# A change to a kernel

A Trainium2 kernel in raw Bass. Each change is traced through the code before it is run; then its result is given, and at the end why.

## The inputs

From the reference program:

~~~python
D_MODEL = 1024
BATCH = 1
SEQ = 512
DEPTH = 1
CHUNK = 64
QBLK = 128
N_HEADS_A = 4
HEAD_DIM_A = 64
V_DIM_A = 2 * HEAD_DIM_A
ATTN_WIDTH = N_HEADS_A * V_DIM_A
CONV_WIDTH = D_MODEL // 2
CONV_K = 31
N_REL_BUCKETS = 32
REL_MAX_DIST = 128
N_GROUPS = 8
EXPERTS_PER_GROUP = 8
N_EXPERTS = N_GROUPS * EXPERTS_PER_GROUP
TOP_K = 2
D_EXPERT = D_MODEL // 2
MOE_BLK = 128
EPS = 1e-6
Q_COLS = N_HEADS_A * 2 * HEAD_DIM_A
K_COLS = N_HEADS_A * 2 * HEAD_DIM_A
V_COLS = ATTN_WIDTH
GLU_COLS = 2 * CONV_WIDTH
GATE_COLS = 2 * D_MODEL
IN_COLS = Q_COLS + K_COLS + V_COLS + GLU_COLS + GATE_COLS
kernel_name = "hybrid_diffattn_conformer_hmoe_block"
_drawn_inputs = setup_inputs
def setup_inputs(seed: int = 0) -> dict:
    key = jax.random.key(seed)
    ks = jax.random.split(key, 26)
    def nrm(k, shape, scale):
        return jax.random.normal(k, shape, jnp.float32) * scale
    L, D = DEPTH, D_MODEL
    return {
        "x": nrm(ks[0], (BATCH, SEQ, D), 1.0),
        "w_in": nrm(ks[1], (L, D, IN_COLS), D ** -0.5),
        "lambda_q1": nrm(ks[2], (L, HEAD_DIM_A), 0.1),
        "lambda_k1": nrm(ks[3], (L, HEAD_DIM_A), 0.1),
        "lambda_q2": nrm(ks[4], (L, HEAD_DIM_A), 0.1),
        "lambda_k2": nrm(ks[5], (L, HEAD_DIM_A), 0.1),
        "g_subln": 1.0 + nrm(ks[6], (L, V_DIM_A), 0.02),
        "rel_bias": nrm(ks[7], (N_REL_BUCKETS, N_HEADS_A), 0.2),
        "w_attn_up": nrm(ks[8], (L, ATTN_WIDTH, D), ATTN_WIDTH ** -0.5),
        "w_dw": nrm(ks[9], (L, CONV_K, CONV_WIDTH), CONV_K ** -0.5),
        "b_dw": nrm(ks[10], (L, CONV_WIDTH), 0.02),
        "g_conv_ln": 1.0 + nrm(ks[11], (L, CONV_WIDTH), 0.02),
        "b_conv_ln": nrm(ks[12], (L, CONV_WIDTH), 0.02),
        "w_conv_pw2": nrm(ks[13], (L, CONV_WIDTH, D), CONV_WIDTH ** -0.5),
        "b_conv_pw2": nrm(ks[14], (L, D), 0.02),
        "w_out": nrm(ks[15], (L, D, D), D ** -0.5),
        "g_mix": 1.0 + nrm(ks[16], (L, D), 0.02),
        "g_ffn": 1.0 + nrm(ks[17], (L, D), 0.02),
        "w_router_group": nrm(ks[18], (L, D, N_GROUPS), D ** -0.5),
        "b_router_group": nrm(ks[19], (L, N_GROUPS), 0.01),
        "w_router_expert": nrm(ks[20], (L, D, N_EXPERTS), D ** -0.5),
        "b_router_expert": nrm(ks[21], (L, N_EXPERTS), 0.01),
        "w_exp_gate": nrm(ks[22], (L, N_EXPERTS, D, D_EXPERT), D ** -0.5),
        "w_exp_up": nrm(ks[23], (L, N_EXPERTS, D, D_EXPERT), D ** -0.5),
        "w_exp_down": nrm(ks[24], (L, N_EXPERTS, D_EXPERT, D), D_EXPERT ** -0.5),
        "g_final": 1.0 + nrm(ks[25], (D,), 0.02),
    }
def setup_inputs(seed=0):
    import zlib
    import numpy as np
    out = dict(_drawn_inputs(seed))
    spreads = {}
    factors = {'g_subln': 10.534,
     'g_conv_ln': 13.082,
     'b_conv_ln': 13.62,
     'b_conv_pw2': 10.194,
     'b_router_group': 25.118,
     'b_router_expert': 30.363,
     'g_final': 7.924,
     'lambda_k2': 2.728,
     'g_ffn': 5.582}
    for name, (base, spread) in spreads.items():
        noise = np.random.default_rng([zlib.crc32(name.encode()), seed]).standard_normal(out[name].shape)
        drawn = base * np.exp(spread * noise) if base else spread * noise
        out[name] = __import__('jax').numpy.asarray(drawn.astype(out[name].dtype))
    for name, factor in factors.items():
        out[name] = (out[name] * factor).astype(out[name].dtype)
    return out
~~~

## The kernel

This version passes the check below. Parts that the changes do not touch are left out, as marked.

~~~python
import math
from contextlib import ExitStack
import numpy as np
import concourse.bass as bass
from concourse import mybir
F32 = mybir.dt.float32
I32 = mybir.dt.int32
U32 = mybir.dt.uint32
ALU = mybir.AluOpType
ACT = mybir.ActivationFunctionType
X = mybir.AxisListType.X
P = 128
SEQ, D = 512, 1024
T = SEQ // P
KD = D // P
CHUNK = 64
HEADS, HD, VD = 4, 64, 128
CW = 512
KC = CW // P
TAPS = 31
BUCKETS, MAX_DIST = 32, 128
GROUPS, EPG = 8, 8
NE = GROUPS * EPG
DE = 512
BLK = 64
AHEAD = 2
MAXB = 80
MINLOOP = 2 * SEQ // BLK - AHEAD
NW = 512
# ... lines 30 to 32 left out
FAR = 1.0e6
# ... lines 34 to 57 left out
    put("pos", np.tile(np.arange(BLK), (P, 1)))
    put("block", np.tile(np.arange(MAXB + 1), (P, 1)))
# ... lines 60 to 64 left out
    put("ahead_slot", np.tile(BLK * np.arange(AHEAD), (P, 1)))
# ... lines 66 to 102 left out
def block_kernel(nc, a, out):
    def ap(name):
        return a[name]
    y_dram = nc.dram_tensor("expert_rows", [4 * SEQ, D // 2], F32, kind="Internal").ap()
    bias_dram = nc.dram_tensor("bias_rows", [HEADS, 5 * P], F32, kind="Internal").ap()
    with ExitStack() as ctx:
        def sb(name, shape, dt=F32):
            return ctx.enter_context(nc.sbuf_tensor("sb_" + name, shape, dt))
        def ps(name, shape):
            return ctx.enter_context(nc.psum_tensor("ps_" + name, shape, F32))
        def sem(name):
            return ctx.enter_context(nc.semaphore(name))
# ... lines 115 to 133 left out
        def const(name, rows=P):
            at, w = CONST[name]
            return consts[0:rows, at:at + w]
# ... lines 137 to 150 left out
        onehot = scratch[:, 512:768].rearrange("p (t s) -> p t s", t=T)
# ... lines 152 to 156 left out
        y_sb = scratch[:, 2816:3840].rearrange("p (b s) -> p b s", b=2)
# ... lines 158 to 162 left out
        def temp(*shape, rows=P):
            n = math.prod(shape)
            place = next(s for s in spare if s[1] + n <= 2048)
            view = place[0][0:rows, place[1]:place[1] + n]
            place[1] += n
            if len(shape) == 2:
                view = view.rearrange("p (a b) -> p a b", b=shape[1])
            if len(shape) == 3:
                view = view.rearrange("p (a b c) -> p a b c", b=shape[1], c=shape[2])
            if len(shape) == 4:
                view = view.rearrange("p (a b c d) -> p a b c d", b=shape[1], c=shape[2], d=shape[3])
            return view
        at_row, ge = temp(2 * T, P), temp(2 * T, MAXB + 1)
        in_block, at_pos = temp(2 * T, MAXB), temp(2 * T, BLK)
        hot_e, hot_sum = temp(2, T, NE), temp(T, NE)
        logits, sel, rank = temp(T, GROUPS + NE), temp(T, GROUPS, EPG), temp(T, NE)
        g_e, hot_g, hot_1, hot_2, le = (temp(T, EPG) for _ in range(5))
        gbest, code, m1, m2, d_e, gden, eden = (temp(T) for _ in range(7))
# ... lines 181 to 186 stand in the diff
        ps_t = ps("aT", [P, 512])
        ps_o = ps("o", [P, 512])
        ps_oT = ps("oT", [P, P])
        ps_gu, ps_rows, ps_hTb = bank
        ps_actT = ps_t
        ps_y, ps_slots = ps_s[:, 0, :], ps_s[:, 1, :]
# ... lines 193 to 199 left out
        link_v = sem("link_v")
# ... lines 201 to 213 left out
        xc_ready, sq_ready = sem("xc_ready"), sem("sq_ready")
        ln_ready, u_ready = sem("ln_ready"), sem("u_ready")
        gate_ready, merged = sem("gate_ready"), sem("merged")
        x2_sq, x2_rms = sem("x2_sq"), sem("x2_rms")
# ... lines 218 to 224 stand in the diff
        place_free = sem("place_free")
        gu_used, down_used = sem("gu_used"), sem("down_used")
        hot_b, rows_done, rows_ready = sem("hot_b"), sem("rows_done"), sem("rows_ready")
# ... lines 228 to 235 stand in the diff
        col = [0]
        def cols(n):
            col[0] += n
            assert col[0] <= 512
# ... lines 240 to 246 left out
        wts = cols(2 * T)
        dest = cols(2 * T)
        small_i = sb("small_i", [P, MAXB], I32)
        count_i = sb("count_i", [1, 1], I32)
        slots = sb("slots", [P, MAXB])
        idx = sb("idx", [P, 2], U32)
        tick = sb("tick", [1, 3])
        onorm = sb("onorm", [P, 2, P])
        sq2 = sb("sq2", [P, 2, SEQ])
        ln = sb("ln", [P, SEQ])
# ... lines 257 to 262 left out
        }
        for j in range(4):
            at = OG + 2 * CW + j * NW
# ... lines 266 to 271 stand in the diff
            return bass.ds(6 * (b & 1) + i, n)
        def chunk(name):
            i = CHUNKS.index(name) % NRING
# ... lines 275 to 289 left out
        block = ctx.enter_context(nc.Block())
        @block.sync
        def _(sp):
            for t in range(T):
                sp.dma_start(x[:, t, :], ap("x")[0, t * P:(t + 1) * P, :]).then_inc(in_x[t], 16)
            sp.wait_ge(in_const, 16)
            sp.wait_ge(in_small, 16 * (len(VEC_ROWS) + 2))
            for n, name in enumerate(CHUNKS):
                if n >= NRING:
                    tile_ready(sp, *LAST_TILE[CHUNKS[n - NRING]])
                if name in ("up", "pw2"):
                    src = ap("w_attn_up" if name == "up" else "w_conv_pw2")[0].rearrange("(c p) n -> p c n", p=P)
                    sp.dma_start(chunk(name), src).then_inc(in_ring[n % NRING], 16)
                else:
                    sp.dma_start(chunk(name), chunk_src[name]).then_inc(in_ring[n % NRING], 16)
                if name == "q":
                    sp.dma_start(g_ffn[:, :], ap("g_ffn")[0].partition_broadcast(P)).then_inc(in_router, 16)
                    sp.dma_start(b_r[:, 0:GROUPS], ap("b_router_group")[0].partition_broadcast(P)).then_inc(in_router, 16)
                    sp.dma_start(b_r[:, GROUPS:], ap("b_router_expert")[0].partition_broadcast(P)).then_inc(in_router, 16)
# ... lines 309 to 315 left out
            def load_sixth(b, i, e):
# ... lines 317 to 323 left out
                sp.dma_start(dst, src).then_inc(in_w[i], 16)
            zero, one = slice(0, 1), slice(1, 2)
            sp.wait_ge(scores_done, STEPS)
            load_sixth(0, 4, zero)
            load_sixth(0, 5, zero)
            sp.wait_ge(merged, KD)
            load_sixth(0, 2, zero)
            load_sixth(0, 3, zero)
            tile_ready(sp, *LAST_TILE["up"])
            for i in (2, 3):
                sp.wait_ge(in_w[i], 16)
                load_sixth(1, i, one)
            tile_ready(sp, "out", 2 * T - 1)
            load_sixth(0, 0, zero)
            load_sixth(0, 1, zero)
# ... lines 339 to 345 stand in the diff
                e = sp.value_load(small_i[0:1, bass.ds(i, 1)], min_val=0, max_val=NE - 1)
                for sixth in range(6):
                    if sixth in (0, 2):
                        sp.wait_ge(gu_used, 2 * i + 1 + sixth // 2)
                    if sixth == 4:
                        sp.wait_ge(down_used, i + 1)
                    sp.wait_ge(in_w[sixth], 16 * i + 32)
# ... lines 353 to 359 stand in the diff
                    .then_inc(in_y[t], 16)
            for t in range(T):
                sp.wait_ge(fin_ready, t + 1)
                sp.dma_start(out[0, t * P:(t + 1) * P, :], x[:, t, :]).then_inc(out_done, 16)
            sp.wait_ge(out_done, 16 * T)
        @block.gpsimd
# ... lines 366 to 372 stand in the diff
            pool.wait_ge(bias_out, 16)
            for h in range(HEADS):
# ... lines 375 to 396 stand in the diff
            def link(ins):
                n_link[0] += 1
                ins.then_inc(link_s, 1)
                act_e.wait_ge(link_s, n_link[0])
# ... lines 401 to 416 left out
            act_e.activation(scratch[0:HEADS, 0:512], ps_s[0:HEADS, 0, :], ACT.Copy).then_inc(rb_ready, 1)
            act_e.activation(scratch[0:HEADS, 512:640], ps_s[0:HEADS, 1, 0:P], ACT.Copy).then_inc(rb_ready, 1)
# ... lines 419 to 433 left out
            for m in range(HEADS):
                tile_ready(act_e, "k", m)
                act_e.activation(kT[:, m, :], bank_of("k", m)[:, :], ACT.Copy).then_inc(copied("k", m), 1)
            for t in range(T):
                tile_ready(act_e, "v", t)
                act_e.activation(v_sb[:, t, :], bank_of("v", t)[:, :], ACT.Copy).then_inc(copied("v", t), 1)
# ... lines 440 to 446 left out
            def copy_aT(s):
# ... lines 448 to 451 left out
                act_e.activation(aT[:, s % 2, 0:n], ps_t[:, 0:n], ACT.Copy).then_inc(aT_ready, 1)
# ... lines 453 to 461 left out
            for s in range(STEPS + 2):
                if 1 <= s <= STEPS:
                    copy_aT(s - 1)
                if s < STEPS:
                    exps(s)
                    tile_ready(act_e, "gate", s)
                    act_e.activation(gates[:, s, :], bank_of("gate", s)[:, :], ACT.Copy).then_inc(copied("gate", s), 1)
# ... lines 469 to 497 left out
            for t in range(T):
                tile_ready(act_e, "hT", 2 * t + 1)
                act_e.activation(h2T(t)[:, 4:8, :], bank_of("hT", 2 * t + 1)[:, :].rearrange("p (c s) -> p c s", s=P),
                                 ACT.Copy).then_inc(copied("hT", 2 * t + 1), 1)
            act_e.wait_ge(g_exp_in, 1)
# ... lines 503 to 509 stand in the diff
                act_e.wait_ge(actT_done, b + 1)
# ... lines 511 to 521 stand in the diff
            for t in range(T):
                act_e.wait_ge(z_ready, t + 1)
                act_e.activation(h2[:, t, :], x[:, t, :], ACT.Square, scale=D ** -0.5,
                                 accum_out=ssq3[:, t:t + 1]).then_inc(z_sq, 1)
                act_e.wait_ge(z_sq, t + 1)
                act_e.activation(rms3[:, t:t + 1], ssq3[:, t:t + 1], ACT.Sqrt, bias=eps_col).then_inc(z_rms, 1)
        @block.vector
        def _(dve):
            n_link = [0]
            def link(ins):
                n_link[0] += 1
                ins.then_inc(link_v, 1)
                dve.wait_ge(link_v, n_link[0])
            dve.memset(small[:, 511:512], EPS).then_inc(eps_set, 1)
            def square_x(t):
                dve.wait_ge(in_x[t], 16)
                dve.tensor_tensor_reduce(out=xn[:, t, :], in0=x[:, t, :], in1=x[:, t, :], scale=1.0 / D, scalar=0.0,
                                         op0=ALU.mult, op1=ALU.add, accum_out=ssq[:, t:t + 1]).then_inc(x_sq, 1)
            def scale_x(t):
                dve.wait_ge(x_rms, t + 1)
                link(dve.reciprocal(rstd[:, t:t + 1], rms[:, t:t + 1]))
                dve.tensor_scalar(xn[:, t, :], x[:, t, :], rstd[:, t:t + 1], None, ALU.mult).then_inc(xn_ready, 1)
# ... lines 544 to 554 left out
            for c in range(1, KD, 2):
                tile_ready(dve, "xT", c)
                dve.tensor_scalar(hT[:, c, :], bank_of("xT", c)[:, :], vec[:, VEC["g_mix"] + c:VEC["g_mix"] + c + 1],
                                  None, ALU.mult).then_inc(copied("xT", c), 1)
# ... lines 559 to 627 left out
            for s in range(STEPS + 2):
# ... lines 629 to 638 left out
                if s == 10:
                    tile_out(dve, "var", 0)
                    link(dve.reciprocal(ln[:, :], ln[:, :]))
                    for c in range(KC):
                        dve.wait_ge(sq_ready, c + 1)
                        dve.tensor_tensor(conv[:, c, :], conv[:, c, :], ln[:, :], ALU.mult).then_inc(ln_ready, 1)
# ... lines 645 to 648 left out
            for m in range(KD):
                dve.wait_ge(gate_ready, 2 * m + 2)
                tile_ready(dve, "yc", m)
                dve.scalar_tensor_tensor(out=gates[:, m + KD, :], in0=bank_of("yc", m)[:, :],
                                         scalar=vec[:, VEC["b_pw2"] + m:VEC["b_pw2"] + m + 1],
                                         in1=gates[:, m + KD, :], op0=ALU.add, op1=ALU.mult).then_inc(copied("yc", m), 1)
# ... lines 655 to 659 left out
                dve.tensor_tensor(gates[:, m, :], gates[:, m, :], gates[:, m + KD, :], ALU.add).then_inc(merged, 1)
            for t in range(T):
                for half in range(2):
                    tile_ready(dve, "out", 2 * t + half)
                    xs = x[:, t, half * NW:(half + 1) * NW]
                    dve.tensor_tensor(xs, xs, bank_of("out", 2 * t + half)[:, :], ALU.add)\
                        .then_inc(copied("out", 2 * t + half), 1)
            dve.wait_ge(in_router, 16 * 5)
            for t in range(T):
                dve.wait_ge(x2_rms, t + 1)
                link(dve.reciprocal(rstd2[:, t:t + 1], rms2[:, t:t + 1]))
                dve.scalar_tensor_tensor(out=h2[:, t, :].rearrange("p (c q) -> p q c", c=KD),
                                         in0=x[:, t, :].rearrange("p (q c) -> p q c", c=KD), scalar=rstd2[:, t:t + 1],
                                         in1=g_ffn[:, :].rearrange("p (q c) -> p q c", c=KD),
                                         op0=ALU.mult, op1=ALU.mult).then_inc(h2_ready, 1)
# ... lines 675 to 678 left out
            NR = GROUPS + NE
            dve.wait_ge(logits_done, 1)
            lg = ps_s[:, 0, 0:T * NR].rearrange("p (t n) -> p t n", n=NR)
            link(dve.tensor_tensor(logits, lg, b_r[:, :].unsqueeze(1).to_broadcast([P, T, NR]), ALU.add))
            def over(v, n):
                return v.unsqueeze(2).to_broadcast([P, v.shape[1], n])
            def first_max(values, best, code, hot):
                link(dve.tensor_reduce(best, values, X, ALU.max))
                link(dve.tensor_tensor(hot, values, over(best, EPG), ALU.is_equal))
                link(dve.scalar_tensor_tensor(out=hot, in0=hot, scalar=-float(EPG), in1=lane8, op0=ALU.mult, op1=ALU.add))
                link(dve.tensor_reduce(code, hot, X, ALU.min))
                link(dve.tensor_tensor(hot, hot, over(code, EPG), ALU.is_equal))
            lane8 = const("lane8").unsqueeze(1).to_broadcast([P, T, EPG])
            first_max(logits[:, :, 0:GROUPS], gbest, code, hot_g)
            dve.tensor_tensor(g_e, logits[:, :, 0:GROUPS], over(gbest, EPG), ALU.subtract).then_inc(g_exp_in, 1)
            group_hot = hot_g.unsqueeze(3).to_broadcast([P, T, GROUPS, EPG])
            link(dve.tensor_tensor(sel, logits[:, :, GROUPS:].rearrange("p t (g j) -> p t g j", g=GROUPS), group_hot,
                                   ALU.mult))
            link(dve.tensor_reduce(le, sel.rearrange("p t g j -> p t j g"), X, ALU.add))
            first_max(le, m1, code, hot_1)
            link(dve.scalar_tensor_tensor(out=le, in0=hot_1, scalar=NEG, in1=le, op0=ALU.mult, op1=ALU.add))
            first_max(le, m2, code, hot_2)
            dve.tensor_tensor(d_e, m2, m1, ALU.subtract).then_inc(e_exp_in, 1)
            for k, hot in enumerate((hot_1, hot_2)):
# ... lines 703 to 767 stand in the diff
            dve.tensor_copy(hTb, ps_hTb[:, :].rearrange("p (c s) -> p c s", s=P)).then_inc(hTb_ready, 1)
# ... lines 769 to 784 stand in the diff
            yb = dense[:, 0:T * 2048].rearrange("p (t k d) -> p t k d", t=T, k=2)
            for t in range(T):
                dve.wait_ge(in_y[t], 16)
                for k in range(2):
                    ins = dve.scalar_tensor_tensor(out=x[:, t, :], in0=yb[:, t, k, :], scalar=wts[:, 2 * t + k:2 * t + k + 1],
                                                   in1=x[:, t, :], op0=ALU.mult, op1=ALU.add)
# ... lines 791 to 795 left out
            for t in range(T):
                dve.wait_ge(z_rms, t + 1)
                link(dve.reciprocal(rstd3[:, t:t + 1], rms3[:, t:t + 1]))
                dve.scalar_tensor_tensor(out=x[:, t, :], in0=x[:, t, :], scalar=rstd3[:, t:t + 1], in1=g_fin[:, :],
                                         op0=ALU.mult, op1=ALU.mult).then_inc(fin_ready, 1)
        @block.tensor
        def _(pe):
            mm = pe.matmul
# ... lines 804 to 808 left out
            def columns(kind, m, name, j, src):
# ... lines 810 to 812 left out
                for c in range(k):
                    last = mm(dst[:, :], w[:, c, j * P:(j + 1) * P], src[:, c, :], start=c == 0, stop=c == k - 1)
                last.then_inc(tile_done, 1)
# ... lines 816 to 819 left out
            for c in range(KC):
                last = pe.transpose(dst[:, P + 32 * c:P + 32 * c + TAPS], taps_row[:, c * P:(c + 1) * P],
                                    ident[0:TAPS, 0:TAPS])
            last.then_inc(tile_done, 1)
# ... lines 824 to 828 left out
            for c in range(KD):
                dst = open_tile("xT", c)
                for t in range(T):
                    last = pe.transpose(dst[:, t * P:(t + 1) * P], xn[:, t, c * P:(c + 1) * P], ident)
                last.then_inc(tile_done, 1)
            for c in range(KD):
                tile_out(pe, "xT", c)
            for kind, name in (("glu_b", "glu_b"), ("glu_a", "glu_a"), ("q", "q"), ("k", "k")):
# ... lines 837 to 839 left out
                if kind == "glu_b":
                    pe.wait_ge(in_strip, 16 * HEADS)
                    for h in range(HEADS):
                        dst = open_tile("strip", h)
                        mm(dst[:, :], const("flip"), strip[:, h, :], start=True, stop=True).then_inc(tile_done, 1)
            chunk_ready(pe, "v")
            for t in range(T):
                dst = open_tile("v", t)
                for c in range(KD):
                    last = mm(dst[:, :], hT[:, c, t * P:(t + 1) * P], chunk("v")[:, c, :], start=c == 0, stop=c == KD - 1)
                last.then_inc(tile_done, 1)
            def scores(s):
# ... lines 852 to 859 left out
                for m in range(2):
                    last = mm(ps_s[:, m, 0:n], qT[m * HD:(m + 1) * HD, h, i * P:(i + 1) * P],
                              kT[m * HD:(m + 1) * HD, h, 0:n], start=True, stop=True)
                last.then_inc(scores_done, 1)
            def transpose_a(s):
# ... lines 865 to 867 left out
                for j in range(s % T + 1):
                    last = pe.transpose(ps_t[:, j * P:(j + 1) * P], a_sb[:, s % 2, j * P:(j + 1) * P], ident)
                last.then_inc(aT_done, 1)
            def products(s):
# ... lines 872 to 875 left out
                for j in range(i + 1):
                    tile_out(pe, "v", j)
                    last = mm(ps_o[:, 0:P], aT[:, s % 2, j * P:(j + 1) * P],
# ... lines 879 to 885 left out
            for s in range(STEPS + 2):
# ... lines 887 to 893 left out
                if s == 5:
                    pe.wait_ge(conv_step, KC * TAPS)
                    dst = open_tile("mean", 0)
                    for c in range(KC):
                        last = mm(dst[:, :], const("ones"), conv[:, c, :], start=c == 0, stop=c == KC - 1)
                    last.then_inc(tile_done, 1)
                if s == 8:
                    dst = open_tile("var", 0)
                    for c in range(KC):
                        pe.wait_ge(sq_ready, c + 1)
                        last = mm(dst[:, :], const("ones"), sq2[:, c % 2, :], start=c == 0, stop=c == KC - 1)
                        if c < KC - 1:
                            last.then_inc(var_step, 1)
                    last.then_inc(tile_done, 1)
# ... lines 908 to 921 left out
            for t in range(T):
                for half in range(2):
                    dst = open_tile("out", 2 * t + half)
                    w = chunk(f"o{half}")
                    for c in range(KD):
                        last = mm(dst[:, :], gates[:, c, t * P:(t + 1) * P], w[:, c, :], start=c == 0, stop=c == KD - 1)
                    last.then_inc(tile_done, 1)
            pe.wait_ge(in_router, 16 * 5)
            NR = GROUPS + NE
            def router(t):
                tile_out(pe, "hT", 2 * t)
                tile_out(pe, "hT", 2 * t + 1)
                for c in range(KD):
                    last = mm(ps_s[:, 0, t * NR:(t + 1) * NR], h2T(t)[:, c, :], w_r[:, c, :], start=c == 0, stop=c == KD - 1)
                if t == T - 1:
                    last.then_inc(logits_done, 1)
            for t in range(T):
                pe.wait_ge(h2_ready, t + 1)
                for half in range(2):
                    dst = open_tile("hT", 2 * t + half)
                    for c in range(4):
                        last = pe.transpose(dst[:, c * P:(c + 1) * P], h2[:, t, (4 * half + c) * P:(4 * half + c + 1) * P], ident)
                    last.then_inc(tile_done, 1)
                if t:
                    router(t - 1)
            router(T - 1)
# ... lines 948 to 970 stand in the diff
                        last = mm(ps_rows[g * BLK:(g + 1) * BLK, :], onehot[:, t, :], h2[:, t, g * NW:(g + 1) * NW],
                                  start=t == 0, stop=t == T - 1)
                if tiles[-1] == T - 1:
                    last.then_inc(rows_done, 1)
            def transpose_rows():
# ... lines 976 to 982 stand in the diff
            transpose_rows()
            def block_products(b, parity):
                pe.wait_ge(hTb_ready, b + 1)
                for half in range(2):
                    pe.wait_ge(in_w[2 * half], 16 * b + 16)
                    pe.wait_ge(in_w[2 * half + 1], 16 * b + 16)
                    for c in range(4):
                        for g in range(2):
                            last = mm(ps_gu[g * BLK:(g + 1) * BLK, :].rearrange("p (a n) -> p a n", a=2),
                                      hTb[:, c, half * BLK:(half + 1) * BLK],
                                      weights[:, place(parity, 2 * half, 2), c, g * 256:(g + 1) * 256],
                                      start=half + c == 0, stop=half * c == 3)
                    last.then_inc(gu_used, 1)
                pe.wait_ge(hot_b, b + 2)
                gather(range(T - 1))
                pe.wait_ge(act_ready, b + 1)
                for c in range(2):
                    last = pe.transpose(ps_actT[:, c * P:(c + 1) * P], act[:, c * P:(c + 1) * P], ident)
                last.then_inc(actT_done, 1)
                gather([T - 1])
                pe.wait_ge(actT_ready, b + 1)
                for half in range(2):
                    pe.wait_ge(in_w[4 + half], 16 * b + 16)
                    for j in range(2):
                        for g in range(2):
                            last = mm(ps_y[g * BLK:(g + 1) * BLK, :], actT[:, j, half * BLK:(half + 1) * BLK],
                                      weights[:, place(parity, 4 + half), 2 * j + g, :],
                                      start=half + j == 0, stop=half * j == 1)
                    if half == 0:
                        pe.wait_ge(rows_ready, b + 2)
                        transpose_rows()
# ... lines 1014 to 1019 stand in the diff
                    block_products(2 * i + parity + AHEAD, parity)
            with pe.If((nblk & 1) > 0):
                block_products(nblk + (AHEAD - 1), 0)
_INS = ["x", "w_in", "lambda_q1", "lambda_k1", "lambda_q2", "lambda_k2", "g_subln", "rel_bias", "w_attn_up", "w_dw",
        "b_dw", "g_conv_ln", "b_conv_ln", "w_conv_pw2", "b_conv_pw2", "w_out", "g_mix", "g_ffn", "w_router_group",
        "b_router_group", "w_router_expert", "b_router_expert", "w_exp_gate", "w_exp_up", "w_exp_down", "g_final"]
def kernel(**inputs):
# ... lines 1027 to 1036 left out
    out = nc.dram_tensor("out_0", (1, SEQ, D), F32, kind="ExternalOutput").ap()
# ... lines 1038 to 1040 left out
~~~

## The check

Each version is built for the chip and then run in the instruction-level simulator with its race detector on. The run must end, and the outputs must be finite and agree with the reference within bounds. A version can fail by a data race, a semaphore race, a deadlock, NaN or inf, wrong values, a read of memory that it has not written, or a refusal by the build. The simulator fills memory that was never written with NaN and refuses most reads of bytes that still belong to an earlier tile.

## Change 1, to the kernel above

~~~diff
--- before.py
+++ after.py
@@ -181,6 +181,7 @@
         eblk_b, table_m = temp(P, rows=NE), temp(MAXB, rows=NE)
         ecount, eblk, eend, ecmp = temp(1, rows=NE), temp(1, rows=NE), temp(1, rows=NE), temp(SEQ // BLK, rows=NE)
         over_64, extra = temp(T, AHEAD), temp(AHEAD)
+        slot_of = temp(2 * T)
         first_slot, dest64, dblk, dpos = temp(NE), temp(2 * T), temp(2 * T), temp(2 * T)
         bank = [ps(f"proj{i}", [P, 512]) for i in range(NBANK)]
         ps_s = ps("scores", [P, 2, 512])
@@ -218,7 +219,7 @@
         h2_ready = sem("h2_ready")
         logits_done, g_exp_in, g_exp = sem("logits_done"), sem("g_exp_in"), sem("g_exp")
         e_exp_in, e_exp = sem("e_exp_in"), sem("e_exp")
-        hot_ready, count_done = sem("hot_ready"), sem("count_done")
+        hot_ready, count_done, rank_done = sem("hot_ready"), sem("count_done"), sem("rank_done")
         nblk_ready, start_done = sem("nblk_ready"), sem("start_done")
         table_in, table_done, slots_in, slots_done = sem("table_in"), sem("table_done"), sem("slots_in"), sem("slots_done")
         in_w = [sem(f"in_w{i}") for i in range(6)]
@@ -228,8 +229,9 @@
         hTb_done, hTb_ready = sem("hTb_done"), sem("hTb_ready")
         gsig_ready, act_ready = sem("gsig_ready"), sem("act_ready")
         actT_done, actT_ready = sem("actT_done"), sem("actT_ready")
-        y_free, y_ready, idx_ready, y_out = sem("y_free"), sem("y_ready"), sem("idx_ready"), sem("y_out")
-        routed = sem("routed")
+        y_free, y_ready, idx_ready = sem("y_free"), sem("y_ready"), sem("idx_ready")
+        y_out = [sem(f"y_out{i}") for i in range(2)]
+        listed = sem("listed")
         loop_v = sem("loop_v")
         in_gfin, in_y = sem("in_gfin"), [sem(f"in_y{t}") for t in range(T)]
         z_ready, z_sq, z_rms, fin_ready, out_done = sem("z_ready"), sem("z_sq"), sem("z_rms"), sem("fin_ready"), sem("out_done")
@@ -266,6 +268,8 @@
             chunk_src[f"g{j}"] = w_in[:, :, at:at + NW]
         w_out = ap("w_out")[0].rearrange("(c p) n -> p c n", p=P)
         chunk_src["o0"], chunk_src["o1"] = w_out[:, :, 0:NW], w_out[:, :, NW:D]
+        def of_parity(b):
+            return slice(b % 2, b % 2 + 1) if isinstance(b, int) else bass.ds(b & 1, 1)
         def place(b, i, n=1):
             if isinstance(b, int):
                 return slice(6 * (b % 2) + i, 6 * (b % 2) + i + n)
@@ -339,7 +343,7 @@
             for i in (4, 5, 0, 1):
                 sp.wait_ge(in_w[i], 16)
                 load_sixth(1, i, one)
-            sp.wait_ge(routed, 1)
+            sp.wait_ge(listed, 1)
             sp.dma_start(g_fin[:, :], ap("g_final").partition_broadcast(P)).then_inc(in_gfin, 16)
             nblk = sp.value_load(count_i[0:1, 0:1], min_val=MINLOOP, max_val=MAXB - AHEAD)
             with sp.Fori(0, nblk) as i:
@@ -353,7 +357,8 @@
                     if sixth == 0:
                         sp.sem_inc(place_free, 1)
                     load_sixth(i + AHEAD, sixth, bass.ds(e, 1))
-            sp.wait_ge(y_out, 16 * nblk + 16 * AHEAD)
+            sp.wait_ge(y_out[0], 16 * ((nblk + AHEAD + 1) // 2))
+            sp.wait_ge(y_out[1], 16 * ((nblk + AHEAD) // 2))
             for t in range(T):
                 dst = dense[:, t * 2048:(t + 1) * 2048]
                 sp.dma_start(dst, y_dram[4 * t * P:4 * (t + 1) * P, :].rearrange("(p r) n -> p (r n)", r=4))\
@@ -366,7 +371,6 @@
         def _(pool):
             pool.memset(pad[:, :, 0:TAPS - 1], 0.0).then_inc(pad_zero, 1)
             pool.memset(tick[:, 0:2], 0.0).then_inc(tick_set, 1)
-            pool.memset(tick[:, 2:3], 0.0).then_inc(y_free, 1)
             pool.wait_ge(tick_set, 1)
             pool.wait_ge(rb_ready, 2)
             pool.dma_start(bias_dram, scratch[0:HEADS, 0:5 * P]).then_inc(bias_out, 16)
@@ -375,22 +379,31 @@
                 row = bias_dram[h, 0:SEQ]
                 pool.dma_start(strip[:, h, :], bass.AP(tensor=row.tensor, offset=row.offset, ap=[[1, P], [1, SEQ]]))\
                     .then_inc(in_strip, 16)
-            pool.wait_ge(routed, 1)
-            def scatter(b):
+            def scatter(b, parity):
                 pool.wait_ge(y_ready, b + 1)
                 pool.wait_ge(tick_set, b + 1)
                 pool.tensor_tensor(tick[:, 1:2], tick[:, 0:1], tick[:, 0:1], ALU.mult).then_inc(tick_set, 1)
                 pool.indirect_dma_start(
-                    out=y_dram, out_offset=bass.IndirectOffsetOnAxis(ap=idx[:, 0:1], axis=0),
-                    in_=y_sb[:, 0, :], in_offset=None, bounds_check=4 * SEQ - 1, oob_is_err=False).then_inc(y_out, 16)
-                pool.wait_ge(y_out, 16 * b + 16)
-                pool.wait_ge(y_free, b + 1)
+                    out=y_dram, out_offset=bass.IndirectOffsetOnAxis(ap=idx[:, parity:parity + 1], axis=0),
+                    in_=y_sb[:, parity, :], in_offset=None, bounds_check=4 * SEQ - 1,
+                    oob_is_err=False).then_inc(y_out[parity], 16)
+            def release(b, parity, count):
+                pool.wait_ge(y_out[parity], 16 * count)
+                if not (isinstance(b, int) and b == 0):
+                    pool.wait_ge(y_free, b)
                 pool.tensor_tensor(tick[:, 2:3], tick[:, 0:1], tick[:, 0:1], ALU.mult).then_inc(y_free, 1)
-            for b in range(AHEAD):
-                scatter(b)
+            scatter(0, 0)
+            scatter(1, 1)
+            release(0, 0, 1)
+            pool.wait_ge(listed, 1)
             nblk = pool.value_load(count_i[0:1, 0:1], min_val=MINLOOP, max_val=MAXB - AHEAD)
-            with pool.Fori(0, nblk) as i:
-                scatter(i + AHEAD)
+            with pool.Fori(0, nblk // 2) as i:
+                scatter(2 * i + 2, 0)
+                release(2 * i + 1, 1, i + 1)
+                scatter(2 * i + 3, 1)
+                release(2 * i + 2, 0, i + 2)
+            with pool.If((nblk & 1) > 0):
+                scatter(nblk + (AHEAD - 1), 0)
         @block.scalar
         def _(act_e):
             n_link = [0]
@@ -503,7 +516,6 @@
             act_e.activation(g_e, g_e, ACT.Exp).then_inc(g_exp, 1)
             act_e.wait_ge(e_exp_in, 1)
             act_e.activation(d_e, d_e, ACT.Exp).then_inc(e_exp, 1)
-            act_e.wait_ge(routed, 1)
             def block_scalar(b):
                 act_e.wait_ge(gu_used, 2 * b + 2)
                 act_e.activation(gsig, ps_gu[:, 0:256], ACT.Silu).then_inc(gsig_ready, 1)
@@ -511,11 +523,14 @@
                 act_e.activation(actT, ps_actT[:, 0:256].rearrange("p (c s) -> p c s", s=P), ACT.Copy)\
                     .then_inc(actT_ready, 1)
                 act_e.wait_ge(down_used, b + 1)
-                act_e.wait_ge(y_free, b + 1)
+                if not isinstance(b, int):
+                    act_e.wait_ge(y_free, b - 1)
                 act_e.wait_ge(idx_ready, b + 1)
-                act_e.activation(y_sb[:, 0, :], ps_y, ACT.Copy).then_inc(y_ready, 1)
+                act_e.activation(y_sb[:, of_parity(b), :].rearrange("p a s -> p (a s)"), ps_y, ACT.Copy)\
+                    .then_inc(y_ready, 1)
             for b in range(AHEAD):
                 block_scalar(b)
+            act_e.wait_ge(listed, 1)
             nblk = act_e.value_load(count_i[0:1, 0:1], min_val=MINLOOP, max_val=MAXB - AHEAD)
             with act_e.Fori(0, nblk) as i:
                 block_scalar(i + AHEAD)
@@ -703,65 +718,71 @@
                 link(dve.tensor_tensor(hot_e[:, k].rearrange("p t (g j) -> p t g j", g=GROUPS), group_hot,
                                        hot.unsqueeze(2).to_broadcast([P, T, GROUPS, EPG]), ALU.mult))
             dve.tensor_tensor(hot_sum, hot_e[:, 0], hot_e[:, 1], ALU.add).then_inc(hot_ready, 1)
-            dve.wait_ge(g_exp, 1)
-            link(dve.tensor_reduce(gden, g_e, X, ALU.add))
-            dve.wait_ge(e_exp, 1)
-            link(dve.tensor_scalar(eden, d_e, 1.0, None, ALU.add))
-            link(dve.tensor_tensor(eden, eden, gden, ALU.mult))
-            w_tk = wts.rearrange("p (t k) -> p t k", k=2)
-            link(dve.reciprocal(w_tk[:, :, 0], eden))
-            link(dve.tensor_tensor(w_tk[:, :, 1], w_tk[:, :, 0], d_e, ALU.mult))
+            pos8 = const("pos").unsqueeze(1).to_broadcast([P, 2 * T, BLK])
+            pos4 = const("pos").unsqueeze(1).to_broadcast([P, T, BLK])
+            ranks = ps_o[:, 0:T * NE].rearrange("p (t e) -> p t e", t=T)
             dve.wait_ge(count_done, 1)
             link(dve.tensor_copy(ecount, ps_t[0:NE, 0:1]))
             link(dve.tensor_scalar(ecmp, const("block", NE)[:, 0:SEQ // BLK], float(BLK), ecount, ALU.mult, ALU.is_lt))
             link(dve.tensor_reduce(eblk, ecmp, X, ALU.add))
             link(dve.tensor_scalar(eblk, eblk, const("ahead", NE), 0.0, ALU.subtract, ALU.max))
             dve.tensor_scalar(eblk_b, const("ones", NE), eblk, None, ALU.mult).then_inc(nblk_ready, 1)
+            dve.wait_ge(rank_done, 1)
+            link(dve.tensor_tensor(onehot, over(ranks[:, :, 0], BLK), pos4, ALU.is_equal))
+            dve.tensor_tensor(onehot, onehot, over(hot_sum[:, :, 0], BLK), ALU.mult).then_inc(hot_b, 1)
             dve.wait_ge(start_done, 1)
+            link(dve.tensor_scalar(eend, ps_t[0:NE, 128:129], 0.0, None, ALU.add))
+            dve.tensor_scalar(table_m, const("block", NE)[:, 0:MAXB], eend, None, ALU.is_ge).then_inc(table_in, 1)
+            link(dve.tensor_copy(count_i[0:1, 0:1], ps_t[0:1, 192:193]))
             link(dve.tensor_scalar(first_slot, ps_t[:, 64:64 + NE], float(BLK), float(AHEAD * BLK), ALU.mult, ALU.add))
-            link(dve.tensor_scalar(eend, ps_t[0:NE, 128:129], 0.0, None, ALU.add))
-            link(dve.tensor_copy(count_i[0:1, 0:1], ps_t[0:1, 192:193]))
-            dve.tensor_scalar(table_m, const("block", NE)[:, 0:MAXB], eend, None, ALU.is_ge).then_inc(table_in, 1)
-            link(dve.tensor_tensor(extra, first_slot[:, 0:AHEAD], const("ahead_slot"), ALU.subtract))
-            link(dve.tensor_scalar(extra, extra, -float(BLK), None, ALU.add))
+            dve.wait_ge(table_done, 1)
+            link(dve.tensor_scalar(small_i[0:1, :], ps_oT[0:1, 0:MAXB], float(NE - 1), None, ALU.min))
+            dve.engine_nop().then_inc(listed, 1)
+            link(dve.scalar_tensor_tensor(out=extra, in0=first_slot[:, 0:AHEAD], scalar=-float(BLK),
+                                          in1=const("ahead_slot"), op0=ALU.add, op1=ALU.subtract))
             link(dve.tensor_copy(first_slot[:, 0:AHEAD], const("ahead_slot")))
-            ranks = ps_o[:, 0:T * NE].rearrange("p (t e) -> p t e", t=T)
-            link(dve.tensor_scalar(over_64, ranks[:, :, 0:AHEAD], float(BLK), None, ALU.is_ge))
-            link(dve.tensor_tensor(over_64, over_64, extra.unsqueeze(1).to_broadcast([P, T, AHEAD]), ALU.mult))
-            link(dve.tensor_tensor(rank, ps_o[:, 0:T * NE].rearrange("p (t e) -> p t e", t=T),
-                                   first_slot.unsqueeze(1).to_broadcast([P, T, NE]), ALU.add))
+            link(dve.scalar_tensor_tensor(out=over_64, in0=ranks[:, :, 0:AHEAD], scalar=float(BLK),
+                                          in1=extra.unsqueeze(1).to_broadcast([P, T, AHEAD]),
+                                          op0=ALU.is_ge, op1=ALU.mult))
+            link(dve.tensor_tensor(rank, ranks, first_slot.unsqueeze(1).to_broadcast([P, T, NE]), ALU.add))
             link(dve.tensor_tensor(rank[:, :, 0:AHEAD], rank[:, :, 0:AHEAD], over_64, ALU.add))
-            d_tk = dest.rearrange("p (t k) -> p t k", k=2)
             for k in range(2):
-                link(dve.tensor_tensor(hot_sum, hot_e[:, k], rank, ALU.mult))
-                link(dve.tensor_reduce(d_tk[:, :, k], hot_sum, X, ALU.add))
-            blocks64 = const("block").unsqueeze(1).to_broadcast([P, 2 * T, MAXB + 1])
-            link(dve.tensor_scalar(dest64, dest, 1.0 / BLK, None, ALU.mult))
-            link(dve.tensor_tensor(ge, over(dest64, MAXB + 1), blocks64, ALU.is_ge))
-            link(dve.tensor_reduce(dblk, ge, X, ALU.add))
-            link(dve.scalar_tensor_tensor(out=dpos, in0=dblk, scalar=-float(BLK), in1=dest, op0=ALU.mult, op1=ALU.add))
-            link(dve.tensor_scalar(dpos, dpos, float(BLK), None, ALU.add))
-            link(dve.tensor_tensor(in_block, ge[:, :, 0:MAXB], ge[:, :, 1:MAXB + 1], ALU.subtract))
-            pos8 = const("pos").unsqueeze(1).to_broadcast([P, 2 * T, BLK])
-            link(dve.tensor_tensor(at_pos, over(dpos, BLK), pos8, ALU.is_equal))
-            link(dve.tensor_tensor(at_row[:, :, 0:BLK], at_pos, over(const("row"), BLK), ALU.mult))
-            dve.tensor_copy(at_row[:, :, BLK:P], at_row[:, :, 0:BLK]).then_inc(slots_in, 1)
-            dve.wait_ge(slots_done, 1)
-            link(dve.tensor_scalar(slots[:, :], ps_slots[:, 0:MAXB], 0.0, FAR, ALU.is_equal, ALU.mult))
-            link(dve.scalar_tensor_tensor(out=slots[:, :], in0=ps_slots[:, 0:MAXB], scalar=const("half"), in1=slots[:, :],
-                                          op0=ALU.add, op1=ALU.add))
-            dve.wait_ge(table_done, 1)
-            link(dve.tensor_scalar(small_i[0:1, :], ps_t[0:1, 256:256 + MAXB], float(NE - 1), None, ALU.min))
+                link(dve.tensor_tensor(hot_e[:, k], hot_e[:, k], rank, ALU.mult))
+                link(dve.tensor_reduce(slot_of.rearrange("p (t k) -> p t k", k=2)[:, :, k], hot_e[:, k], X, ALU.add))
+            dve.tensor_scalar(dest, slot_of, -float(BLK), None, ALU.add).then_inc(loop_v, 2)
+            def prepare_slots():
+                blocks64 = const("block").unsqueeze(1).to_broadcast([P, 2 * T, MAXB + 1])
+                link(dve.tensor_scalar(dest64, slot_of, 1.0 / BLK, None, ALU.mult))
+                link(dve.tensor_tensor(ge, over(dest64, MAXB + 1), blocks64, ALU.is_ge))
+                link(dve.tensor_reduce(dblk, ge, X, ALU.add))
+                link(dve.scalar_tensor_tensor(out=dpos, in0=dblk, scalar=-float(BLK), in1=slot_of,
+                                              op0=ALU.mult, op1=ALU.add))
+                link(dve.tensor_scalar(dpos, dpos, float(BLK), None, ALU.add))
+                link(dve.tensor_tensor(in_block, ge[:, :, 0:MAXB], ge[:, :, 1:MAXB + 1], ALU.subtract))
+                link(dve.tensor_tensor(at_pos, over(dpos, BLK), pos8, ALU.is_equal))
+                link(dve.tensor_tensor(at_row[:, :, 0:BLK], at_pos, over(const("row"), BLK), ALU.mult))
+                dve.tensor_copy(at_row[:, :, BLK:P], at_row[:, :, 0:BLK]).then_inc(slots_in, 1)
+            def take_slots():
+                dve.wait_ge(slots_done, 1)
+                link(dve.tensor_scalar(slots[:, :], ps_slots[:, 0:MAXB], 0.0, FAR, ALU.is_equal, ALU.mult))
+                link(dve.scalar_tensor_tensor(out=slots[:, :], in0=ps_slots[:, 0:MAXB], scalar=const("half"),
+                                              in1=slots[:, :], op0=ALU.add, op1=ALU.add))
+            def weigh_choices():
+                dve.wait_ge(g_exp, 1)
+                link(dve.tensor_reduce(gden, g_e, X, ALU.add))
+                dve.wait_ge(e_exp, 1)
+                link(dve.tensor_scalar(eden, d_e, 1.0, None, ALU.add))
+                link(dve.tensor_tensor(eden, eden, gden, ALU.mult))
+                w_tk = wts.rearrange("p (t k) -> p t k", k=2)
+                link(dve.reciprocal(w_tk[:, :, 0], eden))
+                link(dve.tensor_tensor(w_tk[:, :, 1], w_tk[:, :, 0], d_e, ALU.mult))
             hot_k = onehot2.rearrange("p t k s -> p (t k) s")
             def next_onehot(before, after):
-                if before is not None:
-                    dve.wait_ge(loop_v, before)
+                dve.wait_ge(loop_v, before)
                 dve.tensor_tensor(hot_k, over(dest, BLK), pos8, ALU.is_equal).then_inc(loop_v, 1)
                 dve.wait_ge(loop_v, after)
                 dve.tensor_scalar(dest, dest, -float(BLK), None, ALU.add).then_inc(loop_v, 1)
                 dve.tensor_tensor(onehot, onehot2[:, :, 0, :], onehot2[:, :, 1, :], ALU.add).then_inc(hot_b, 1)
-            dve.engine_nop().then_inc(routed, 1)
-            next_onehot(None, 1)
             dve.wait_ge(rows_done, 1)
             dve.tensor_copy(rows_sb, ps_rows[:, :]).then_inc(rows_ready, 1)
             dve.wait_ge(hTb_done, 1)
@@ -769,16 +790,22 @@
             def block_vector(b, block_slots):
                 dve.wait_ge(rows_done, b + 1)
                 next_onehot(2 * b + 2, 2 * b + 3)
+                if isinstance(b, int) and b == 0:
+                    prepare_slots()
                 dve.wait_ge(gsig_ready, b + 1)
                 dve.tensor_tensor(act, gsig, ps_gu[:, 256:512], ALU.mult).then_inc(act_ready, 1)
                 dve.wait_ge(rows_done, b + 2)
                 dve.tensor_copy(rows_sb, ps_rows[:, :]).then_inc(rows_ready, 1)
                 dve.wait_ge(hTb_done, b + 2)
                 dve.tensor_copy(hTb, ps_hTb[:, :].rearrange("p (c s) -> p c s", s=P)).then_inc(hTb_ready, 1)
-                dve.wait_ge(y_free, b + 1)
-                dve.tensor_copy(idx[:, 0:1], block_slots).then_inc(idx_ready, 1)
+                if isinstance(b, int) and b == 0:
+                    take_slots()
+                if not isinstance(b, int):
+                    dve.wait_ge(y_free, b - 1)
+                dve.tensor_copy(idx[:, of_parity(b)], block_slots).then_inc(idx_ready, 1)
             for b in range(AHEAD):
                 block_vector(b, slots[:, b:b + 1])
+            weigh_choices()
             nblk = dve.value_load(count_i[0:1, 0:1], min_val=MINLOOP, max_val=MAXB - AHEAD)
             with dve.Fori(0, nblk) as i:
                 block_vector(i + AHEAD, slots[:, AHEAD:][:, bass.ds(i, 1)])
@@ -948,23 +975,25 @@
             ones, before = const("ones"), const("before")
             pe.wait_ge(hot_ready, 1)
             for t in range(T):
-                mm(ps_t[0:NE, 0:1], hot_sum[:, t, :], ones[:, 0:1], start=t == 0, stop=t == T - 1)
-            for t in range(T):
-                for u in range(t + 1):
-                    last = mm(ps_o[:, t * NE:(t + 1) * NE], ones if u < t else before, hot_sum[:, u, :],
-                              start=u == 0, stop=u == t)
+                last = mm(ps_t[0:NE, 0:1], hot_sum[:, t, :], ones[:, 0:1], start=t == 0, stop=t == T - 1)
             last.then_inc(count_done, 1)
+            mm(ps_o[:, 0:T * NE], before, hot_sum.rearrange("p t e -> p (t e)"), start=True, stop=False)
+            for u in range(T - 1):
+                last = mm(ps_o[:, (u + 1) * NE:T * NE].rearrange("p (t e) -> p t e", e=NE), ones,
+                          hot_sum[:, u:u + 1, :].to_broadcast([P, T - 1 - u, NE]), start=False, stop=u == T - 2)
+            last.then_inc(rank_done, 1)
             pe.wait_ge(nblk_ready, 1)
             mm(ps_t[:, 64:64 + NE], eblk_b, before[0:NE, 0:NE], start=True, stop=True)
             mm(ps_t[0:NE, 128:129], before[0:NE, 0:NE], eblk, start=True, stop=False)
             mm(ps_t[0:NE, 128:129], ident[0:NE, 0:NE], eblk, start=False, stop=True)
             mm(ps_t[0:1, 192:193], eblk, ones[0:NE, 0:1], start=True, stop=True).then_inc(start_done, 1)
             pe.wait_ge(table_in, 1)
-            mm(ps_t[0:1, 256:256 + MAXB], ones[0:NE, 0:1], table_m, start=True, stop=True).then_inc(table_done, 1)
-            pe.wait_ge(slots_in, 1)
-            for j in range(2 * T):
-                last = mm(ps_slots[:, 0:MAXB], at_row[:, j, :], in_block[:, j, :], start=j == 0, stop=j == 2 * T - 1)
-            last.then_inc(slots_done, 1)
+            mm(ps_oT[0:1, 0:MAXB], ones[0:NE, 0:1], table_m, start=True, stop=True).then_inc(table_done, 1)
+            def slot_rows():
+                pe.wait_ge(slots_in, 1)
+                for j in range(2 * T):
+                    last = mm(ps_slots[:, 0:MAXB], at_row[:, j, :], in_block[:, j, :], start=j == 0, stop=j == 2 * T - 1)
+                last.then_inc(slots_done, 1)
             def gather(tiles=range(T)):
                 for t in tiles:
                     for g in range(2):
@@ -976,7 +1005,6 @@
                 for c in range(4):
                     last = pe.transpose(ps_hTb[:, c * P:(c + 1) * P], rows_sb[:, c * P:(c + 1) * P], ident)
                 last.then_inc(hTb_done, 1)
-            pe.wait_ge(routed, 1)
             pe.wait_ge(hot_b, 1)
             gather()
             pe.wait_ge(rows_ready, 1)
@@ -1014,6 +1042,9 @@
                 last.then_inc(down_used, 1)
             for b in range(AHEAD):
                 block_products(b, b)
+                if b == 0:
+                    slot_rows()
+            pe.wait_ge(listed, 1)
             nblk = pe.value_load(count_i[0:1, 0:1], min_val=MINLOOP, max_val=MAXB - AHEAD)
             with pe.Fori(0, nblk // 2) as i:
                 for parity in range(2):
~~~

### Trace

1. Hunks in order.
- New temp `slot_of`; new semaphores `rank_done`, `y_out[0..1]`, `listed`; `routed` removed; helper `of_parity`.
- SP: waits `listed`; final wait split over `y_out[0]`, `y_out[1]`.
- Pool: memset of `tick[:, 2:3]` (first `y_free` increment) removed; `scatter` by parity; `release` split off; loop over pairs plus an `If`.
- ACT: `routed` wait removed; `y_sb` by parity; `y_free` wait becomes `b - 1`; `listed` wait before `value_load`.
- DVE: first `onehot` built from `ranks` in `ps_o`; table read from `ps_oT`; `prepare_slots`, `take_slots`, `weigh_choices` deferred; `loop_v` += 2; `idx` by parity; no `listed` wait.
- PE: ranks by four wide matmuls, `rank_done`; table into `ps_oT`; `slot_rows` after block 0; `listed` wait.

2. Ranks. The first matmul has `start=True` over 256 columns, under 512. The matmuls u = 0, 1, 2 add `ones`·`hot_sum[:, u]` onto tiles u+1..3, whose bits the first one set. The sums equal the old ones. The moving operand has a step-0 middle dim; dim 0 is still the partition, so the rule of the Trainium skill's "SBUF — State Buffer" (partitions from dim 0 alone) holds. PE does not write `ps_o` again in the printed lines, and DVE reads it after `rank_done`.

3. First `onehot`. It is `rank == pos` times `hot_sum[:, :, 0]`: expert 0's first 64 tokens, block 0. `first_slot[0]` is 0, so this equals the old compare of `dest`. PE's reads of `hot_sum` end before `rank_done`; the k loop now overwrites `hot_e`, whose reader is the `hot_sum` add, ordered through `hot_ready`, `count_done`.

4. `loop_v`. Before: `next_onehot(None, 1)` left 2 and `dest` = slot − 64. Now `dest = slot_of − 64` with += 2. Block 0 waits 2, compares (3), waits 3, subtracts (4); block 1 waits 4 and 5. The counts agree, and the value jumps 0 to 2 with no wait on 1 left. `hot_b` is 1 after the first `onehot`, 2 after block 0's `next_onehot`, matching `hot_b >= b + 2`.

5. `ps_t` against DVE. After `start_done` DVE reads columns 128, 192 and 64:128. The table matmul fires after `table_in`, while DVE still reads 192 and 64:128, but it now writes `ps_oT`, another tensor. PE's next write of `ps_t` is `ps_actT` in block 0, behind `act_ready >= 1`, which DVE increments after those linked reads. Earlier readers of `ps_oT` belong to the attention phase; their lines are left out, and `merged`, `h2_ready` lie between.

6. Does `slot_rows` collide? It writes `ps_slots = ps_s[:, 1, :]`, 2 KiB after `ps_y`, so the next bank. ACT's copy of `ps_y` runs on bank 0 of `ps_s`. `take_slots` reads after `slots_done`. Cycle test: PE block 0 needs `act_ready` 1 and `rows_ready` 2; DVE gives them after `prepare_slots` and before `take_slots`; `hTb_done` 2 comes from PE's `transpose_rows` inside block 0, before `slot_rows`; `slots_in` is already 1. ACT block 0 waits `idx_ready` 1, given after `take_slots`. PE block 1 waits `actT_ready` 2, which ACT gives after its block 0 copy of `ps_y`, so `ps_y` is not overwritten early and no cycle forms.

7. Temps live longer. `at_row`, `ge`, `in_block`, `at_pos` are now written during block 0, and `g_e`, `d_e`, `gden`, `eden` are read after block 1. What `spare` overlays is left out. SP's in-loop weight loads begin after `listed` and `gu_used >= 1`, into `weights`; whether these share bytes with `spare` is not printed.

8. `y_free` by hand. `release(0,0,1)` gives 1; trip i gives 2i+2 and 2i+3, so release of block r gives r+1. ACT and DVE for block b ≥ 2 wait `b − 1`, the release of block b−2, the same parity. Block 2 waits 1; block 3 waits 2, given by `release(1,1,1)` after `scatter(2)`, which needs `y_ready` 3. With `nblk` = 14 the last block is 15, needing 14; release(13) in trip 6 gives it. With `nblk` = 15, block 16 needs 15; release(14) in trip 6 gives it. Each tick write of `tick[:, 2:3]` after the first waits `y_free >= b`, the previous write. The removed memset left `tick[:, 2:3]` unwritten, but it is only an output.

9. `y_out[parity]`. Can two DMAs share one in flight, as the Trainium skill's "DMA: Bandwidth & Descriptors" warns? `scatter(2)` is issued after `release(0)` waited 16; `scatter(3)` after `release(1,1,1)` waited `y_out[1] >= 16`; `scatter(2i+4)` after `release(2i+2, 0, i+2)` waited 16(i+2), the count of even blocks 0..2i+2. One DMA per semaphore. SP: `nblk` = 14 gives 8 and 8; 15 gives 9 and 8. Both match the scatters. Pool increments `y_out[0]` without a clear, and SP waits for the total. `tick_set`: 1, then b+2 after scatter b; the wait `b + 1` is met.

10. Two scatters may now write `y_dram` together, blocks b and b+1, on different semaphores. `scatter(1)` is issued with no wait on `scatter(0)`'s `y_out[0]`. The rows differ by data (each choice sits in one slot, empty slots get `FAR` and are skipped). Both name `out=y_dram` whole; how a detector scopes an indirect destination, the Trainium skill does not say. On the chip the written rows are disjoint.

11. `count_i` readers. SP, Pool, ACT and PE wait `listed`, incremented by `engine_nop` after the linked `small_i` write and the linked `count_i` copy. DVE's `value_load` follows its own link wait on that copy. `small_i` is read by SP after `listed`.

12. Removed `routed` waits. ACT block 0 starts on `gu_used` 2; PE starts on `hot_b` 1; Pool on `y_ready` 1, which follows `idx_ready` 1, so `idx` is written. The first `gather` writes `ps_rows` and reads `onehot`; DVE's `next_onehot` in block 0 waits `rows_done` 1. `onehot` in `scratch` is written earlier than before, yet after `rank_done`, past the attention use.

13. Same-engine neighbours on DVE. `table_m` (unlinked) reads `eend`, linked. `dest` is read after the `loop_v` wait. `prepare_slots` reads `slot_of`, linked; its last copy reads a linked write. `idx` copy reads `slots`, linked in `take_slots`. `hot_k` rewrite in block b+1 follows `rows_done >= b + 2`, after `hot_b`. `wts` is linked before the final use. `extra` = first_slot − 64 − ahead_slot, unchanged. `over_64` takes one PSUM input, as does `rank`; `over(ranks[:, :, 0], BLK)` is one PSUM input, element aligned.

14. Dynamic writes. `y_sb[:, ds(b & 1, 1), :]` and `idx[:, ds]` are 4-byte SBUF writes at register offsets; `y_sb` has shape [P, 2, 512] and `idx` [P, 2], both in range. ACT's write of parity p is held by `y_free >= b − 1` against the DMA read of block b−2; the DMA of b−1 reads the other half.

15. Weighing. Counts close, no cycle was found, and the values equal the old routing. The riskiest new access is the pair of overlapping scatters into `y_dram`, closed by disjoint slot rows and by `pool.wait_ge(y_out[parity], 16 * count)` per parity; next come the longer-lived temps, whose placement is unprinted. A data race report there is possible but not shown; the forecast is a pass.

Verdict before the run: it passes the check (chance of passing: 62 in 100).

### Result

The version passed the check.

## Why change 1 passed

A near version failed with a data race:

~~~text
PsumBankConflict: PSUM bank conflict (core 0): PE WRITE(ps_aT) and the earlier DVE READ(ps_aT) both use PSUM bank 5, partitions 0-31, and nothing orders them: the earlier instruction is DVE instruction #398 and engine PE is only synchronized with DVE instructions through #397.
Prior Instruction I-1646 : DVE TensorCopy out=[dt.int32@sb_count_i_set:[[1, 1], [1, 1]]] in=[dt.float32@ps_aT_set+192:[[512, 1], [1, 1]]]  update:S[link_v]++1
[cut]
~~~

From that version to this one:

~~~diff
--- before.py
+++ after.py
@@ -737,5 +737,5 @@
             link(dve.tensor_scalar(first_slot, ps_t[:, 64:64 + NE], float(BLK), float(AHEAD * BLK), ALU.mult, ALU.add))
             dve.wait_ge(table_done, 1)
-            link(dve.tensor_scalar(small_i[0:1, :], ps_t[0:1, 256:256 + MAXB], float(NE - 1), None, ALU.min))
+            link(dve.tensor_scalar(small_i[0:1, :], ps_oT[0:1, 0:MAXB], float(NE - 1), None, ALU.min))
             dve.engine_nop().then_inc(listed, 1)
             link(dve.scalar_tensor_tensor(out=extra, in0=first_slot[:, 0:AHEAD], scalar=-float(BLK),
@@ -989,5 +989,5 @@
             mm(ps_t[0:1, 192:193], eblk, ones[0:NE, 0:1], start=True, stop=True).then_inc(start_done, 1)
             pe.wait_ge(table_in, 1)
-            mm(ps_t[0:1, 256:256 + MAXB], ones[0:NE, 0:1], table_m, start=True, stop=True).then_inc(table_done, 1)
+            mm(ps_oT[0:1, 0:MAXB], ones[0:NE, 0:1], table_m, start=True, stop=True).then_inc(table_done, 1)
             def slot_rows():
                 pe.wait_ge(slots_in, 1)
~~~

The tightest place is the table matmul on PE. The change moves `then_inc(table_in, 1)` ahead of two DVE reads of `ps_t`: the `count_i` copy from `ps_t[0:1, 192:193]` and `first_slot` from `ps_t[:, 64:64 + NE]`. PE waits only for `table_in`, so its matmul is unordered with both.

In the near version the matmul wrote `ps_t[0:1, 256:256 + MAXB]`. The message names the pair: DVE #398, the `TensorCopy` from `ps_aT_set+192` into `count_i`, against a PE write to `ps_aT`, bank 5, partitions 0-31, with PE synchronized only through #397, likely the `table_m` instruction. Columns 192 and 256 to 335 are disjoint, but `ps_t` is 512 fp32, one bank. The Trainium skill's "PSUM — Partial Sum Buffer" gives the rule and agrees with the message: two engines on one bank and quadrant collide, even at different addresses.

The passing version writes and reads the table at `ps_oT[0:1, 0:MAXB]`, another tensor, and no conflict was reported. In the kernel before the change the same `ps_t` matmul was safe because `table_in` came after the linked reads of columns 64:128, 128 and 192. PE's next write of `ps_t` waits on `act_ready`, which DVE gives after those reads. The chip was not run.

The trace in hindsight. The forecast was right. Step 5 decided it: it saw that the table matmul fires while DVE still reads columns 192 and 64:128 of `ps_t`, and closed this on the move to `ps_oT`. Step 15 ranked the overlapping scatters above it. Steps 5, 7 and 12 rested on left-out lines: earlier readers of `ps_oT`, what `spare` overlays, earlier uses of `scratch`. Step 5's "another tensor" does mean another bank: `ps_t`, 512 fp32, fills its 2 KiB bank, so `ps_oT` cannot lie in it. The pass settles these, and step 10's doubt over the two scatters into `y_dram`, for the simulator on these inputs only.

To carry over. When a change moves a semaphore increment earlier on DVE or ACT, list the PSUM reads and writes that now follow it, and check that the matmul it releases is ordered with them by another wait or writes a different bank or quadrant, not merely different columns.
